# A change to a kernel

A Trainium2 kernel in Tile. Each change is traced through the code before it is run; then its result is given, and at the end why.

## The inputs

From the reference program:

~~~python
D_MODEL = 1024
BATCH = 1
SEQ = 256
DEPTH = 2
D_MLSTM = D_MODEL
N_MLSTM_HEADS = 4
MLSTM_HEAD_DIM = D_MLSTM // N_MLSTM_HEADS
D_CONV = D_MODEL
N_CONV_GROUPS = 8
D_MIX = D_MLSTM + D_CONV
D_IN_PROJ = 2 * D_MLSTM + 2 * D_CONV
MLSTM_CONV_K = 4
CONFORMER_CONV_K = 31
CHUNK = 128
D_FF = 4 * D_MODEL
N_ADA = 6
EPS = 1e-6
DEPTH_2 = 1
MEM_LEN = 256
RMS_EPS = 1e-6
NEG_INF = -1e30
FORCE = 1e6
POOL_WINDOWS = (2, 4, 8, 16)
POOL_GROUPS = len(POOL_WINDOWS)
POOL_GROUP_DIM = D_MODEL // 8
POOL_WIDTH = POOL_GROUPS * POOL_GROUP_DIM
NSA_HEADS = 16
NSA_KV_HEADS = 4
NSA_GROUP = NSA_HEADS // NSA_KV_HEADS
HEAD_DIM = 64
NSA_WIDTH = NSA_HEADS * HEAD_DIM
KV_WIDTH = NSA_KV_HEADS * HEAD_DIM
CMP_LEN = 32
CMP_STRIDE = 16
SEL_BLOCK = 64
N_SELECT = 16
WINDOW = 512
NSA_Q_BLOCK = 64
X_HEADS = 4
X_HEAD_DIM = 128
X_WIDTH = X_HEADS * X_HEAD_DIM
N_BUCKETS = 32
MAX_DISTANCE = 128
PEER_HEADS = 8
N_KEYS = 128
N_EXPERTS = N_KEYS * N_KEYS
PEER_QDIM = 256
PEER_HALF = PEER_QDIM // 2
def setup_inputs(seed=0):
    out = dict(first_inputs(seed))
    for name, value in second_inputs(seed + 1).items():
        if name != "x":
            out[name + "_2"] = value
    return out
def setup_inputs(seed=0):
    import zlib
    import numpy as np
    out = dict(_drawn_inputs(seed))
    spreads = {}
    factors = {'b_conv_m': 5.224,
     'g_mh': 3.716,
     'b_dw': 3.966,
     'g_cn': 2.967,
     'b_cn': 8.0,
     'pe_k_2': 64.0,
     'g_mem_2': 8.0,
     'g_ffn_2': 5.874,
     'rel_bias_2': 3.061,
     'pool_scale_2': 3.895}
    for name, (base, spread) in spreads.items():
        noise = np.random.default_rng([zlib.crc32(name.encode()), seed]).standard_normal(out[name].shape)
        drawn = base * np.exp(spread * noise) if base else spread * noise
        out[name] = __import__('jax').numpy.asarray(drawn.astype(out[name].dtype))
    for name, factor in factors.items():
        out[name] = (out[name] * factor).astype(out[name].dtype)
    return out
~~~

## The kernel

This version passes the check below. Parts that the changes do not touch are left out, as marked.

~~~python
import math
from contextlib import ExitStack
import concourse.bass as bass
import concourse.tile as tile
from concourse import mybir
from concourse._compat import with_exitstack
F32 = mybir.dt.float32
F32R = mybir.dt.float32r
U32 = mybir.dt.uint32
AF = mybir.ActivationFunctionType
OP = mybir.AluOpType
PSUM = bass.MemoryType.PSUM
P = 128
T = 256
D = 1024
KC = 8
# ... lines 17 to 26 left out
        COLS[_n, _l] = (NCOL, _w)
        NCOL += _w
for _n, _w in (("c", 8), ("g_mix_2", 8), ("pool_scale_2", 4), ("g_mem_2", 8), ("g_ffn_2", 8), ("g_final_2", 8)):
    COLS[_n] = (NCOL, _w)
    NCOL += _w
CONST = {}
NCONST = 0
for _n, _w in (("ident", 128), ("sel_i", 128), ("sel_f", 128), ("sel_b", 512), ("diag", 32), ("has", 1), ("rcnt", 64)):
    CONST[_n] = (NCONST, _w)
    NCONST += _w
class Stream:
    RAW, HI, LO = 4, 4, 3
    def __init__(self, nc, pool):
        self.nc, self.pool = nc, pool
        self.units = []
        self.n_dma = self.n_hi = self.n_lo = self.n_use = 0
        self.raw, self.hi, self.lo = {}, {}, {}
# ... lines 44 to 51 stand in the diff
                t = self.pool.tile([P, KC, P], F32, name="wraw", tag="wraw", bufs=self.RAW)
                nc.sync.dma_start(t, self.units[self.n_dma])
                self.raw[self.n_dma] = t
# ... lines 55 to 67 stand in the diff
                self.n_lo += 1
                moved = True
            if not moved:
                break
    def next(self):
        self.pump()
        i = self.n_use
        assert i < self.n_lo
        self.n_use += 1
        return self.hi.pop(i), self.lo.pop(i)
@with_exitstack
def build(ctx: ExitStack, tc: tile.TileContext, A, out, stop=None):
# ... lines 80 to 85 stand in the diff
    sm = ctx.enter_context(tc.tile_pool(name="sm", bufs=2))
    ps = ctx.enter_context(tc.tile_pool(name="ps", bufs=1, space=PSUM))
    dram = ctx.enter_context(tc.tile_pool(name="dram", bufs=1, space=bass.MemoryType.DRAM))
    b1_stack = ExitStack()
    b1 = b1_stack.enter_context(tc.tile_pool(name="b1", bufs=1))
    def big(name, shape=(P, KC, T), dt=F32):
        return act.tile(list(shape), dt, name=name, tag="act")
    def small(name, n=T, bufs=2):
        return sm.tile([P, n], F32, name=name, tag=name, bufs=bufs)
    def mm_bank():
        return ps.tile([P, 512], F32, name="mm", tag="mm", bufs=2)
    def aux_bank():
        return ps.tile([P, 512], F32, name="aux", tag="aux", bufs=2)
    def acc_bank():
        return ps.tile([P, 512], F32, name="acc", tag="acc", bufs=4)
    mm = nc.tensor.matmul
    sc = nc.scalar
# ... lines 103 to 105 left out
    def col(name, l=None, i=0, n=1):
        o, w = COLS[(name, l)] if l is not None else COLS[name]
# ... lines 108 to 118 left out
    ones = {}
    for d in (1, 128, 256):
        ones[d] = const.tile([P, P], F32, name=f"ones{d}")
        nc.gpsimd.memset(ones[d], 1.0 / d)
# ... lines 123 to 132 left out
    def split_chunk(src, hi, lo):
        sc.copy(hi, src)
        pending.append(lambda: ve.tensor_tensor(out=lo, in0=src, in1=hi.bitcast(F32), op=OP.subtract))
    later = []
    def run_later():
        while later:
            later.pop(0)()
    bgq, fillq = [], []
    credit = [0.0]
    def bg(budget):
        credit[0] += budget
        while bgq and credit[0] > 0:
            try:
                credit[0] -= next(bgq[0]) or 1.0
            except StopIteration:
                bgq.pop(0)
        if not bgq:
            credit[0] = 0.0
    def fill(n):
        while n > 0 and fillq:
            try:
                next(fillq[0])
# ... lines 155 to 160 left out
    ws = Stream(nc, wp)
    def three(o, hi, lo, rhs, start, stop):
        xh, xl = rhs
        mm(o, hi, xh, start=start, stop=False)
        mm(o, hi, xl, start=False, stop=False)
        mm(o, lo, xh, start=False, stop=stop)
    def unit(rhs, o, start, stop):
        flush()
        hi, lo = ws.next()
# ... lines 170 to 173 left out
    def unit_pair(rhs, outs):
        flush()
        w = [ws.next() for _ in outs]
# ... lines 177 to 183 left out
    def sum_acc(o, sq, k):
        mm(o[:, :T], ones[1], sq, start=k == 0, stop=k == KC - 1)
    def rstd_of(o):
        r = small("rs_r")
        tab(LNEXP)
        sc.activation(r, o[:, :T], AF.Ln, bias=eps, scale=1.0 / D)
        sc.activation(r, r, AF.Exp, scale=-0.5)
        return r
    def sumsq(src):
        o = aux_bank()
        for k in range(KC):
            q = small("sq", bufs=2)
            sc.activation(q, src[:, k, :], AF.Square)
            sum_acc(o, q, k)
        return o
    def modulated(src, o, scale, shift, pump=False):
        r = rstd_of(o)
        hi, lo = big("h_h", dt=F32R), big("h_l", dt=F32R)
        for k in range(KC):
            t = small("ta", bufs=3)
            ve.tensor_tensor(out=t, in0=src[:, k, :], in1=r, op=OP.mult)
            h = small("tb", bufs=3)
            sc.activation(h, t, AF.Identity, bias=0.0 if shift is None else shift[:, k:k + 1],
# ... lines 207 to 214 stand in the diff
        s = b1.tile([P, KC], F32, name="premod", tag="premod", bufs=2)
        ve.scalar_tensor_tensor(out=s, in0=mods[l][:, isc * 8:isc * 8 + 8], scalar=1.0, in1=col(g, l, n=8),
                                op0=OP.add, op1=OP.mult)
        return s
    def gated(l, g, igt):
# ... lines 220 to 230 stand in the diff
        fill(2)
        o = aux_bank()
        for k in range(KC):
            t = small("ta", bufs=3)
            ve.tensor_tensor(out=t, in0=y[:, k, :], in1=r, op=OP.mult)
            ve.tensor_tensor(out=x[:, k, :], in0=x[:, k, :], in1=t, op=OP.add)
            q = small("sq", bufs=2)
            sc.activation(q, x[:, k, :], AF.Square)
            sum_acc(o, q, k)
            if k % 2:
                fill(1)
        return o
    tab(SILU)
    csil = const.tile([P, KC], F32, name="csil")
    sc.activation(csil, col("c", n=8), AF.Silu)
    crep = const.tile([P, KC, 32], F32, name="crep")
    ve.tensor_copy(crep, csil[:, :, None].to_broadcast([P, KC, 32]))
    mods = [const.tile([P, 48], F32, name=f"mod{l}") for l in range(L1)]
    def ada(l, part, bank, ahead, eng):
        wt = {}
        def load(n):
            if n < 4:
                wt[n] = big("wada", (P, 2, D))
                eng.dma_start(wt[n], A["w_ada"][l, 2 * n * P:2 * (n + 1) * P, part * D:(part + 1) * D].rearrange(
                    "(a p) d -> p a d", a=2))
        for n in range(ahead):
            load(n)
        yield ADA
        o = bank()
        for n in range(4):
            w = wt.pop(n)
            for a in range(2):
                for g in range(4):
                    mm(o[32 * g:32 * g + 32, 0:T], crep[:, 2 * n + a, :], w[:, a, g * T:(g + 1) * T],
                       start=n == 0 and a == 0, stop=n == 3 and a == 1, tile_position=(0, 32 * g))
            load(n + ahead)
            yield ADA
        row = b1.tile([P, 512], F32, name="wide", tag="wide", bufs=3)
        sc.copy(row[:, 0:T], o[:, 0:T])
        yield 1.0
        tr = bank()
        for b in range(2):
            nc.tensor.transpose(tr[:, b * P:(b + 1) * P], row[:, b * P:(b + 1) * P], ident)
        m = mods[l][:, part * 8:(part + 1) * 8]
        src = tr[:, 0:T].rearrange("p (b g r) -> p g b r", b=2, g=4)[:, :, :, 0]
        ve.tensor_tensor(out=m.rearrange("p (g b) -> p g b", b=2), in0=src,
                         in1=col("b_ada", l, part * 8, 8).rearrange("p (g b) -> p g b", b=2), op=OP.add)
        yield 1.0
    rvd = dram.tile([16, 384], F32, name="rvd")
    def bias_rows():
# ... lines 281 to 285 left out
        o = aux_bank()
# ... lines 287 to 291 left out
    def memory_prep():
        mt = big("mem")
        nc.gpsimd.dma_start(mt, A["memT"])
        yield
        o = aux_bank()
        for k in range(KC):
            q = small("sq", bufs=2)
            sc.activation(q, mt[:, k, :], AF.Square)
            later.append(lambda q=q, k=k: sum_acc(o, q, k))
            if k % 2:
                yield
# ... lines 303 to 305 left out
        yield
        for k in range(KC):
            t = small("tb", bufs=3)
# ... lines 309 to 311 left out
            if k % 2:
                yield
        memo["h"] = pairs(hi, lo)
        memo["kv"] = big("mkv", (P, 2, 4, T))
        yield
    def memory_keys():
        for c in range(4):
            o = mm_bank()
            hi, lo = ws.next()
            for k in range(KC):
                three(o[:, :T], hi[:, k, :], lo[:, k, :], memo["h"][k], k == 0, k == KC - 1)
                if k % 2:
                    yield
            sc.copy(memo["kv"][:, 0, c, :], o[:, :T])
    def memory_values():
        outs = [mm_bank(), mm_bank()]
        for _ in token_major(memo["h"], outs, 4, 512):
            yield
        for s in range(2):
            sc.copy(memo["kv"][:, 1, 2 * s:2 * s + 2, :].rearrange("p a b -> p (a b)"), outs[s])
    def token_major(rhs, outs, n_units, n):
        per = 1024 // n
        for u in range(n_units):
            hi, lo = ws.next()
            h2 = hi.rearrange("p a b -> p (a b)")
            l2 = lo.rearrange("p a b -> p (a b)")
            for s in range(2):
                for i in range(per):
# ... lines 340 to 346 left out
                    if n == 512 or i % 2:
                        yield
    if stop is None or stop < 2:
        for l in range(L1 if stop is None else stop + 1):
            for u in range(54):
                ws.add(A["wA"][l, u])
            if l == 1 and stop is None:
                for u in range(4):
                    ws.add(A["wB"][u])
            for u in range(54, 118):
                ws.add(A["wA"][l, u])
    if stop is None or stop >= 2:
        for u in range(4 if stop is None else 0, N_B):
            ws.add(A["wB"][u])
        for j in range(STORE):
            ws.add(A["pu"][j])
        for j in range(P):
            if j + STORE < P:
                ws.add(A["pu"][j + STORE])
            ws.add(A["pv"][:, j, :].rearrange("i (c d) -> i c d", c=KC))
    apad = [b1.tile([P, 288], F32, name=f"apad{i}") for i in range(2)]
    xpad = [b1.tile([P, 3 + T], F32, name=f"xpad{i}") for i in range(3)]
    for t in apad + xpad:
        nc.gpsimd.memset(t, 0.0)
    cvd = [dram.tile([D, 288], F32, name=f"cvd{l}") for l in range(L1)]
    def layer(l, xo):
        h = modulated(x, xo, premod(l, "g_pre_mix", 1), mods[l][:, 0:8], l == 0)
        tab(SILU)
        wg = b1.tile([P, 24, 32], F32, name="wg", tag="wg", bufs=1)
        nc.gpsimd.dma_start(wg, A["wg"][l])
# ... lines 377 to 383 stand in the diff
                return
            r = b1.tile([P, 4, 284], F32, name="cwin", tag="cwin", bufs=2)
            src = cvd[l][:, :]
            for j in range(4):
                nc.sync.dma_start(r[32 * j:32 * j + 32],
                                    bass.AP(tensor=src.tensor, offset=src.offset + c * P * 288 + j,
                                            ap=[[288, 32], [32 * 288, 4], [1, 284]]))
            t = b1.tile([P, 32, 32], F32, name="ctap", tag="ctap", bufs=2)
            nc.gpsimd.tensor_tensor(out=t, in0=col("w_dw", l, c * 32, 32)[:, :, None].to_broadcast([P, 32, 32]),
                                    in1=cc("diag")[:, None, :].to_broadcast([P, 32, 32]), op=OP.mult)
            win[c] = (r, t)
        def conv31(c):
            o = aux_bank()
            r, t = win.pop(c)
            for k in range(8):
                for g in range(4):
                    mm(o[32 * g:32 * g + 32, 0:T], t[:, g * 8 + k, :], r[:, g, 4 * k:4 * k + T], start=k == 0,
                       stop=k == 7, tile_position=(0, 32 * g))
                if k % 2:
                    yield
            conv_load(c + 2)
            sc.activation(cv[:, c, :], o[:, 0:T], AF.Identity, bias=col("b_dw", l, c), scale=0.5)
        def conv_norm(c2):
            mu = aux_bank()
            cp2 = cv[:, 2 * c2:2 * c2 + 2, :].rearrange("p a b -> p (a b)")
            mm(mu, ones[128], cp2, start=True, stop=True)
            ve.tensor_tensor(out=cp2, in0=cp2, in1=mu, op=OP.subtract)
            sq = b1.tile([P, 512], F32, name="wide", tag="wide", bufs=3)
            sc.activation(sq, cp2, AF.Square)
            yield
            mm(mu, ones[128], sq, start=True, stop=True)
            s2 = b1.tile([P, 512], F32, name="wide", tag="wide", bufs=3)
            tab(LNEXP)
            sc.activation(s2, mu, AF.Ln, bias=eps)
            sc.activation(s2, s2, AF.Exp, scale=-0.5)
            ve.tensor_tensor(out=cp2, in0=cp2, in1=s2, op=OP.mult)
            yield
        for c in range(KC):
            ob, oa = mm_bank(), mm_bank()
# ... lines 423 to 426 left out
            sg = small("sg")
            sc.activation(sg, ob[:, :T], AF.Tanh, scale=0.5)
            bg(1)
# ... lines 430 to 432 left out
            ve.scalar_tensor_tensor(out=ap[:, 30:286], in0=sg, scalar=1.0, in1=oa[:, :T], op0=OP.add, op1=OP.mult)
            nc.gpsimd.dma_start(cvd[l][c * P:(c + 1) * P, :], ap)
            bg(1)
# ... lines 436 to 440 left out
        def taps(c):
            t = small("ta", bufs=3)
            xm = xms.pop(c)
            sc.activation(t, xm[:, 0:T], AF.Identity, scale=col("w_conv_m", l, c * 4), bias=col("b_conv_m", l, c))
            for k in range(1, 4):
                ve.scalar_tensor_tensor(out=t, in0=xm[:, k:k + T], scalar=col("w_conv_m", l, c * 4 + k), in1=t,
                                        op0=OP.mult, op1=OP.add)
            return t
        def conv4(c, t):
            xc = small("tb", bufs=3)
# ... lines 451 to 453 left out
        hg = b1.tile([P, KC], F32, name="hg", tag="hg", bufs=2)
        ve.tensor_scalar(hg, col("g_mh", l, n=8), 0.5, None, op0=OP.mult)
        for c in range(KC):
            o = mm_bank()
            unit(h, o[:, :T], True, True)
            xm = xms[c] = xpad[c % 3]
            sc.copy(xm[:, 3:], o[:, :T])
            split_chunk(xm[:, 3:], xmh[:, c, :], xml[:, c, :])
            bg(1)
            if c:
                conv4(c - 1, t)
            o = mm_bank()
            unit(h, o[:, :T], True, True)
            sc.activation(sz[:, c, :], o[:, :T], AF.Tanh, scale=0.5)
            sc.activation(sz[:, c, :], sz[:, c, :], AF.Identity, scale=hg[:, c:c + 1], bias=hg[:, c:c + 1])
            t = taps(c)
# ... lines 470 to 481 stand in the diff
        for hp in range(2):
            hi, lo = ws.next()
# ... lines 484 to 490 stand in the diff
                        wi = (j * 2 + k) * 2
                        wh = hi[:, wi:wi + 2, :].rearrange("p a b -> p (a b)")
                        wl = lo[:, wi:wi + 2, :].rearrange("p a b -> p (a b)")
                        mm(o[:, :T], xh, wh, start=k == 0, stop=False)
                        mm(o[:, :T], xh, wl, start=False, stop=False)
                        mm(o[:, :T], xl, wh, start=False, stop=k == 1)
                    sc.activation(v[:, s, hd, :], o[:, :T], AF.Copy, accum_out=vsum[:, s, hd:hd + 1])
        vT = big("vT")
        def transpose_v(c2):
            o = aux_bank()
            for j in range(2):
                c = 2 * c2 + j
                for s in range(2):
                    nc.tensor.transpose(o[:, j * T + s * P:j * T + (s + 1) * P],
                                        v[:, s, c // 2, (c % 2) * P:(c % 2 + 1) * P], ident)
            ve.tensor_copy(vT[:, 2 * c2:2 * c2 + 2, :].rearrange("p a b -> p (a b)"), o)
        q, kk = big("q"), big("k")
        n = 0
        for dst in (q, kk):
            for hp in range(2):
                hi, lo = ws.next()
# ... lines 512 to 518 stand in the diff
                                  (xch[:, hd * 2 + k, :], xcl[:, hd * 2 + k, :]), k == 0, k == 1)
                        sc.copy(dst[:, hd * 2 + m, :], o[:, :T])
                transpose_v(n)
                n += 1
        go = aux_bank()
        for i in (4, 5, 2, 3, 0, 1):
            for g in range(4):
                n = i * 4 + g
                src = (q, kk, vT)[n // 8][:, n % 8, :]
                mm(go[32 * g:32 * g + 32, :T], wg[:, n, :], src, start=i == 4, stop=i == 1,
                   tile_position=(0, 32 * g))
# ... lines 530 to 536 stand in the diff
        fg, ig, ft = rows[:, 1, :], rows[:, 2, :], rows[:, 3, :]
        bcum, rr, mx, emt = rows[:, 4, :], rows[:, 5, :], rows[:, 6, :], rows[:, 7, :]
        tab(LNEXP)
        sc.activation(ft, gp[:, 0:T], AF.Abs, bias=col("b_gf", l))
        sc.activation(ft, ft, AF.Exp, scale=-1.0)
        sc.activation(ft, ft, AF.Ln, bias=1.0)
        ve.tensor_scalar(fg, gp[:, 0:T], col("b_gf", l), 0.0, op0=OP.add, op1=OP.min)
        ve.tensor_scalar(ig, gp[:, T:], col("b_gi", l), None, op0=OP.add)
        ss = []
        def scores(hd):
            so = acc_bank()
            ss.append(so)
            for k in range(2):
                kc = hd * 2 + k
                mm(so[:, 0:T], kk[:, kc, 0:P], q[:, kc, :], start=k == 0, stop=k == 1)
            for k in range(2):
                kc = hd * 2 + k
                mm(so[:, T:384], kk[:, kc, P:], q[:, kc, P:], start=k == 0, stop=k == 1)
        for hd in range(4):
            scores(hd)
        ve.tensor_tensor(out=ft, in0=fg, in1=ft, op=OP.subtract)
# ... lines 558 to 564 stand in the diff
        ve.tensor_tensor_scan(mx, one_row, rr, 0.0, op0=OP.mult, op1=OP.max)
        negm = b1.tile([P, 512], F32, name="wide", tag="wide", bufs=3)[:, 0:384]
        ve.tensor_scalar(negm[:, 0:T], mx, -1.0, None, op0=OP.mult)
        ve.tensor_scalar(negm[:, T:], mx[:, P:], -1.0, None, op0=OP.mult)
        rc = b1.tile([P, 2, 4], F32, name="rc", tag="rc", bufs=1)
        ve.tensor_copy(rc, rT[:, 0:T].rearrange("p (s h r) -> p s h r", s=2, h=4)[:, :, :, 0])
# ... lines 571 to 577 stand in the diff
            mm(wb[:, 0:384], cc("sel_b", hd * P, P), negm, start=True, stop=True)
            w = b1.tile([P, 384], F32, name="mw", tag="mw", bufs=2)
            tab(LNEXP)
            sc.activation(w[:, 0:T], wb[:, 0:T], AF.Exp, bias=rc[:, 0, hd:hd + 1])
            sc.activation(w[:, T:], wb[:, T:384], AF.Exp, bias=rc[:, 1, hd:hd + 1])
            for o in (0, T):
                nc.gpsimd.affine_select(w[:, o:o + P], w[:, o:o + P], pattern=[[1, P]], compare_op=OP.is_ge,
                                        fill=0.0, base=0, channel_multiplier=-1)
            wts.append(w)
        weights(0)
        sc.activation(emt, emt, AF.Exp, scale=-1.0)
        den = aux_bank()
        nsb = big("nsb")
        for hd in range(4):
            for s in range(2):
                ve.tensor_scalar(v[:, s, hd, :], v[:, s, hd, :], nv[:, s, hd:hd + 1], None, op0=OP.add)
            sw = b1.tile([P, 384], F32, name="msw", tag="msw", bufs=2)
            ve.scalar_tensor_tensor(out=sw, in0=ss[hd][:, 0:384], scalar=1.0 / 16, in1=wts[hd], op0=OP.mult,
# ... lines 596 to 602 stand in the diff
                mm(no[:, e * T + P:(e + 1) * T], v[:, 1, hd, e * P:(e + 1) * P], sw[:, T:], start=False, stop=True)
            mm(den[32 * hd:32 * hd + 32, 0:T], ones[1][:, 0:32], sw[:, 0:T], start=True, stop=False,
               tile_position=(0, 32 * hd))
            mm(den[32 * hd:32 * hd + 32, P:T], ones[1][:, 0:32], sw[:, T:], start=False, stop=True,
               tile_position=(0, 32 * hd))
            sq = b1.tile([P, 512], F32, name="wide", tag="wide", bufs=3)
            sc.activation(sq, no, AF.Square)
            ve.tensor_tensor(out=nsb[:, 2 * hd:2 * hd + 2, :], in0=no.rearrange("p (a b) -> p a b", a=2),
                             in1=sz[:, 2 * hd:2 * hd + 2, :], op=OP.mult)
            for e in range(2):
                mm(den[32 * hd:32 * hd + 32, T:], ones[256][:, 0:32], sq[:, e * T:(e + 1) * T], start=e == 0,
                   stop=e == 1, tile_position=(0, 32 * hd))
        dd, vv = rows[:, 0, :], rows[:, 1, :]
        sc.activation(dd, den[:, 0:T], AF.Abs)
        ve.tensor_tensor(out=dd, in0=dd, in1=emt, op=OP.max)
        ve.scalar_tensor_tensor(out=dd, in0=dd, scalar=EPS, in1=dd, op0=OP.mult, op1=OP.mult)
        ve.tensor_tensor(out=vv, in0=den[:, T:], in1=dd, op=OP.add)
        ve.tensor_scalar(vv, vv, 1e18, None, op0=OP.min)
# ... lines 621 to 627 stand in the diff
            mm(o[:, 0:T], cc("sel_b", hd * P, P), vv, start=True, stop=True)
            for e in range(2):
                c = hd * 2 + e
# ... lines 631 to 637 stand in the diff
        accs = [acc_bank() for _ in range(4)]
        yo = [accs[m // 2][:, (m % 2) * T:(m % 2 + 1) * T] for m in range(KC)]
        tab(SILU)
        if l == 1 and stop is None:
            bgq.append(memory_prep())
        for m in range(KC):
            unit(hm, yo[m], m % 2 == 0, False)
            sc.activation(cv[:, m, :], cv[:, m, :], AF.Silu, bias=col("b_cn", l, m), scale=col("g_cn", l, m))
            split_chunk(cv[:, m, :], ah[:, m, :], al[:, m, :])
            bg(1)
        if l == 0:
            fillq.append(ada(0, 5, mm_bank, 4, nc.gpsimd))
            fill(1)
        elif stop is None:
            fillq.append(memory_keys())
# ... lines 653 to 664 stand in the diff
        fill(1000)
        accs = [acc_bank() for _ in range(4)]
        yo = [accs[m // 2][:, (m % 2) * T:(m % 2 + 1) * T] for m in range(KC)]
        so = None
        if l == 0 and stop is None:
            bgq.extend(ada(1, n, aux_bank, 2, nc.gpsimd) for n in (0, 2, 3))
        elif l == 1:
            bgq.append(ada(1, 5, aux_bank, 2, nc.gpsimd))
        def square(c, o, fh, fl):
            r = small("ta", bufs=3)
            sc.activation(r, o, AF.Relu)
            f = small("tb", bufs=3)
            sc.activation(f, r, AF.Square)
            split_chunk(f, fh[:, c, :], fl[:, c, :])
        for kg in range(4):
            fh, fl = big("f_h", dt=F32R), big("f_l", dt=F32R)
            for c in range(KC):
                if kg == 0 and c < 2:
                    if c == 0:
                        o2 = [mm_bank()[:, :T] for _ in range(2)]
                        unit_pair(h, o2)
                    square(c, o2[c], fh, fl)
                    continue
                o = mm_bank()
                unit(h, o[:, :T], True, True)
                square(c, o[:, :T], fh, fl)
                bg(1)
            if kg == 3:
                bg(1000)
# ... lines 694 to 699 stand in the diff
                elif stop is None:
                    fillq.append(memory_values())
            for m in range(KC):
# ... lines 703 to 716 stand in the diff
        for l in range(L1):
            xo = layer(l, xo)
            fill(1000)
            if stop == l:
                break
    else:
        xo = sumsq(x)
    b1_stack.close()
    if stop is not None and stop < 2:
        nc.sync.dma_start(out, x)
        return
    if stop is not None:
        finish(memory_prep())
        flush()
        finish(memory_keys())
        finish(memory_values())
    wk_stack = ctx.enter_context(ExitStack())
    wk = wk_stack.enter_context(tc.tile_pool(name="wk", bufs=1))
# ... lines 735 to 742 left out
    for g2 in range(2):
# ... lines 744 to 746 left out
        tzs.append(tz)
# ... lines 748 to 758 left out
    h = modulated(x, xo, col("g_mix_2", n=8), None)
# ... lines 760 to 762 left out
    def tokens(i, outs):
        tok = wk.tile([P, 4, T], F32, name="tok", tag="st", bufs=2)
# ... lines 765 to 770 left out
        for l2 in range(0, 16, 8):
            ve.tensor_tensor(out=blk[:, l2:l2 + 8],
                             in0=tok[:, :, 2 * l2:2 * l2 + 240].rearrange("p g (c l) -> p l g c", l=16)[:, 0:16:2],
                             in1=pe[:, i, l2:l2 + 8][:, :, None, None].to_broadcast([P, 8, 4, 15]), op=OP.add)
        return blk
    def compress(i, blk):
        o = aux_bank()
# ... lines 778 to 781 left out
        for gp in range(2):
            if i == 0:
                for hf in range(2):
                    r = slice(64 * hf, 64 * hf + 64)
                    ve.tensor_copy(kcz[r, 2 * gp + hf, 0:15], o[r, gp * 15:gp * 15 + 15])
            else:
                ve.tensor_copy(vcx[:, gp, :, 0:15], o[:, None, gp * 15:gp * 15 + 15].to_broadcast([P, 4, 15]))
    def spread_vc():
        tr = aux_bank()
        for gp in range(2):
            nc.tensor.transpose(tr[:, gp * P:(gp + 1) * P], vcx[:, gp].rearrange("p a b -> p (a b)"), ident)
# ... lines 793 to 795 left out
    outs = [mm_bank(), mm_bank()]
    unit_pair(h, [o[:, :T] for o in outs])
    blk_k = tokens(0, outs)
    outs = [mm_bank(), mm_bank()]
# ... lines 800 to 804 left out
    o = mm_bank()
    unit(h, o[:, :T], True, True)
    bgT = small("ta", bufs=3)
    sc.activation(bgT, o[:, :T], AF.Tanh, scale=0.5)
    def spread_gates():
        tr = aux_bank()
        for t in range(2):
            nc.tensor.transpose(tr[:, t * P:(t + 1) * P], bgT[:, t * P:(t + 1) * P], ident)
        ve.tensor_scalar(bgs.rearrange("p t b h -> p t (b h)"),
                         tr[:, 0:T].rearrange("p (t n) -> p t n", t=2)[:, :, 0:48], 1.0, 0.5, op0=OP.add,
                         op1=OP.mult)
        ve.tensor_scalar(bgs[:, 0, 0, :], bgs[:, 0, 0, :], cc("has"), None, op0=OP.mult)
    later.append(spread_gates)
    later.append(lambda: compress(1, blk_v))
    q = big("q")
    for c in range(KC):
        o = mm_bank()
        unit(h, o[:, :T], True, True)
        sc.activation(q[:, c, :], o[:, :T], AF.Copy, scale=0.125)
        if c == 0:
            later.append(spread_vc)
# ... lines 826 to 831 left out
    def cmp_steps(g):
        gp = g // 2
        o = aux_bank()
        for r in range(4):
            mm(o[32 * r:32 * r + 32, 0:T], kcz[:, g, :], q[:, gp * 4 + r, :], start=True, stop=True,
               tile_position=(0, 32 * r))
        s = small("tb", bufs=3)
        sc.copy(s, o[:, 0:T])
        yield
        tr = aux_bank()
# ... lines 842 to 845 left out
        ve.tensor_tensor(out=p.rearrange("p t r c -> p t (r c)"), in0=tr[:, 0:T].rearrange("p (t n) -> p t n", t=2),
                         in1=tcm[:, :, 4 * g:4 * g + 4, :].rearrange("p t r c -> p t (r c)"), op=OP.add)
# ... lines 848 to 852 left out
        yield
        ve.tensor_reduce(m2, p3[:, :, 0:15], axis=mybir.AxisListType.X, op=OP.add)
# ... lines 855 to 857 left out
        yield
        tr = aux_bank()
# ... lines 860 to 862 left out
        yield
    def cmp_all():
        gens = [cmp_steps(g) for g in range(4)]
        for n in range(7):
            for g in range(3, -1, -1):
                if 0 <= n - g < 4:
                    next(gens[g])
            yield
    bgq.append(cmp_all())
    for c in range(4):
        o = mm_bank()
        unit(h, o[:, :T], True, True)
        sc.copy(qx[:, c, :], o[:, :T])
        bg(1)
    for br in range(2):
        for gp in range(2):
            o = mm_bank()
            unit(h, o[:, :T], True, True)
            for hf in range(2):
                r = slice(64 * hf, 64 * hf + 64)
                sc.copy(kz[r, 2 * gp + hf, br * T:(br + 1) * T], o[r, :T])
            bg(1)
    bg(100)
    xo2 = []
    def cross():
        xs = 128 ** -0.5
        pt = big("xpt", (P, 4, 2, T))
        xo2.append(big("xo_hl", (P, 2, 4, T), F32R))
        ps_ = {}
        def c1(t, h2):
            if h2 == 0:
                ps_[t] = (wk.tile([P, 4, T], F32, name="xp", tag="st", bufs=2),
# ... lines 895 to 897 left out
            o = acc_bank()
# ... lines 899 to 908 left out
        def c2(t):
# ... lines 910 to 913 left out
        def c3(t, h2):
            p = ps_[t][0]
            tr = aux_bank()
# ... lines 917 to 922 left out
        def c4(hd):
            o = aux_bank()
# ... lines 925 to 929 left out
        yield
        c1(0, 1)
        yield
        c2(0)
        c1(1, 0)
        yield
# ... lines 936 to 938 left out
        yield
        c2(1)
        yield
        c3(1, 0)
        c3(1, 1)
        yield
        for hd in range(0, 4, 2):
            c4(hd)
            c4(hd + 1)
            yield
    bgq.append(cross())
    vt = wk.tile([P, 2, 2, T], F32, name="vt")
    for br in range(2):
        vo = [mm_bank(), mm_bank()]
# ... lines 953 to 957 left out
        bg(2)
    def att_scores(u):
        g, tch, rp = u
        gp = g // 2
        ns = T if tch else P
        st = wk.tile([P, 2, 2, ns], F32, name="st", tag="st", bufs=2)
        for i in range(2):
            hd = g * 4 + rp * 2 + i
            o = acc_bank()
            rhs = kz[:, g, :].rearrange("p (b s) -> p b s", b=2)[:, :, 0:ns]
            mm(o[:, 0:2 * ns], q[:, gp * 4 + rp * 2 + i, tch * P:(tch + 1) * P], rhs, start=True, stop=True)
            tz = tzs[hd // 8][:, hd % 8, ns - 1::-1]
            ve.tensor_tensor(out=st[:, i], in0=o[:, 0:2 * ns].rearrange("p (b s) -> p b s", b=2),
                             in1=tz[:, None, :].to_broadcast([P, 2, ns]), op=OP.add)
        s4 = st.rearrange("p i b s -> p (i b) s")
# ... lines 973 to 979 left out
        return st, f
    def att_scale(u, st, f):
        g, tch, rp = u
        s4 = st.rearrange("p i b s -> p (i b) s")
# ... lines 984 to 989 left out
    def att_transpose(u, st):
# ... lines 991 to 993 left out
        for b2 in range(nb):
            tr = aux_bank()
            for j in range(2):
                br, sb = (b2, j) if nb == 2 else (j, 0)
                for i in range(2):
                    nc.tensor.transpose(tr[:, (j * 2 + i) * P:(j * 2 + i + 1) * P], st[:, i, br, sb * P:(sb + 1) * P],
# ... lines 1000 to 1003 left out
    def att_values(u, pt):
        g, tch, rp = u
        nb = 2 if tch else 1
        gp, hf = g // 2, g % 2
        r = slice(64 * hf, 64 * hf + 64)
        o = acc_bank()
# ... lines 1010 to 1016 left out
        c = gp * 4 + rp * 2
        o2 = o[r, 0:T].rearrange("p (i t) -> p i t", i=2)
        split_chunk(o2, onhl[0][r, c:c + 2, tch * P:(tch + 1) * P], onhl[1][r, c:c + 2, tch * P:(tch + 1) * P])
    def attention():
# ... lines 1021 to 1024 left out
        for i in range(n + 2):
# ... lines 1026 to 1029 left out
            yield
# ... lines 1031 to 1034 left out
            yield
    pl2 = big("pl_hl", (P, 2, 4, T), F32R)
    plh, pll = pl2[:, 0], pl2[:, 1]
    def pool_mix(g, pl):
        o = mm_bank()
        mm(o[:, :T], wgrp[:, g, :], pl, start=True, stop=True)
        t = small("tb", bufs=3)
        sc.activation(t, o[:, :T], AF.Copy, scale=col("pool_scale_2", i=g))
        split_chunk(t, plh[:, g, :], pll[:, g, :])
    for g in range(4):
        o = mm_bank()
# ... lines 1046 to 1050 left out
        while d < w:
            b = small("pa", 16 + T, bufs=2)
            ve.tensor_tensor(out=b[:, d:], in0=a[:, d:], in1=a[:, 0:16 + T - d], op=OP.add)
# ... lines 1054 to 1056 left out
        pl = small("ta", bufs=3)
# ... lines 1058 to 1061 left out
        later.append(lambda g=g, pl=pl: pool_mix(g, pl))
        bg(2)
    bg(1000)
    bgq.append(attention())
    mg = big("mg")
    def merge(br, c, y):
        o = mm_bank()
        unit(h, o[:, :T], True, True)
        sg = small("sg")
        sc.activation(sg, o[:, :T], AF.Tanh, scale=0.5)
        bg(1)
        o = mm_bank()
        flush()
        y(o[:, :T], c)
        if br == 0:
            ve.scalar_tensor_tensor(out=mg[:, c, :], in0=sg, scalar=1.0, in1=o[:, :T], op0=OP.add, op1=OP.mult)
        else:
            t = small("ta", bufs=3)
            ve.scalar_tensor_tensor(out=t, in0=sg, scalar=1.0, in1=o[:, :T], op0=OP.add, op1=OP.mult)
            ve.tensor_tensor(out=mg[:, c, :], in0=mg[:, c, :], in1=t, op=OP.add)
    half = {}
    def y_half(rh, rl, key):
        def f(o, c):
            if c % 2 == 0:
                half[key] = ws.next()
            hi, lo = half[key]
            for k in range(4):
                n = (c % 2) * 4 + k
                three(o, hi[:, n, :], lo[:, n, :], (rh[:, k, :], rl[:, k, :]), k == 0, k == 3)
        return f
    for c in range(KC):
        merge(0, c, y_half(plh, pll, "pool"))
        bg(1)
    for c in range(KC):
        merge(2, c, y_half(xo2[0][:, 0], xo2[0][:, 1], "mem"))
        bg(1)
    bg(10000)
    on = pairs(*onhl)
    mgh, mgl = big("mg_h", dt=F32R), big("mg_l", dt=F32R)
    for c in range(KC):
        merge(1, c, lambda o, c: unit(on, o, True, True))
        split_chunk(mg[:, c, :], mgh[:, c, :], mgl[:, c, :])
# ... lines 1104 to 1112 stand in the diff
    for c in range(KC):
        if c < 2:
            o = outs[c]
        else:
            o = mm_bank()
            unit(mgp, o[:, :T], True, True)
        project(c, o)
    run_later()
    if stop == 2:
        nc.sync.dma_start(out, x)
        return
    wk_stack.close()
    pp = ctx.enter_context(tc.tile_pool(name="pp", bufs=1))
    h = modulated(x, xo, col("g_ffn_2", n=8), None)
    sk = big("sk", (P, 16, P))
    nc.sync.dma_start(sk, A["sk"])
    iota = pp.tile([P, P], F32, name="iota")
# ... lines 1130 to 1132 left out
    icol, jcol, gcol = [pp.tile([P, T], F32, name=n) for n in ("icol", "jcol", "gcol")]
# ... lines 1134 to 1140 left out
    def keys(grp, t, bank):
        for i in range(4):
            hp = grp * 4 + i
            top16(bank[:, i * P:(i + 1) * P], sv[:, t, hp, :], iu[:, t, hp, :])
            yield 1.7
    def route(t):
# ... lines 1147 to 1152 left out
        ve.tensor_tensor(out=cand, in0=s2[:, :, 0, :, None].to_broadcast([P, 8, 16, 16]),
                         in1=s2[:, :, 1, None, :].to_broadcast([P, 8, 16, 16]), op=OP.add)
        best = pp.tile([P, 8, 16], F32, name="best", tag="best", bufs=1)
        pos = pp.tile([P, 2, 8, 16], U32, name="pos", tag="pos", bufs=1)
        yield 2.7
        for hd in range(8):
            top16(cand[:, hd].rearrange("p a b -> p (a b)"), best[:, hd, :], pos[:, 0, hd, :])
            yield 2.4
# ... lines 1161 to 1169 left out
        ve.tensor_reduce(sm8, best, axis=X, op=OP.add)
        ve.reciprocal(sm8, sm8)
        ve.tensor_tensor(out=best, in0=best, in1=sm8[:, :, None].to_broadcast([P, 8, 16]), op=OP.mult)
        yield 2.0
        dst = [best.rearrange("p h k -> p (h k)")]
        for s in range(2):
# ... lines 1176 to 1179 left out
            yield 2.4
            ve.tensor_tensor(out=eq, in0=eq, in1=f2[:, :, s, None, :].to_broadcast([P, 8, 16, 16]), op=OP.mult)
            yield 2.4
            ids = pf[:, s].rearrange("p h k -> p (h k)")
            ve.tensor_reduce(ids, eq.rearrange("p h k a -> p (h k) a"), axis=X, op=OP.add)
            dst.append(ids)
            yield 2.4
        tr = aux_bank()
        for n, d in enumerate(dst):
            nc.tensor.transpose(tr[:, n * P:(n + 1) * P], d, ident)
        for n, d in enumerate((gcol, icol, jcol)):
            ve.tensor_copy(d[:, t * P:(t + 1) * P], tr[:, n * P:(n + 1) * P])
        yield
# ... lines 1193 to 1195 left out
    def onehots(b):
        oa = pp.tile([P, NB, P], F32, name="oa", tag="oa", bufs=2)
        ob = pp.tile([P, NB, P], F32, name="ob", tag="ob", bufs=2)
        for i in range(NB):
            t = b * NB + i
            ve.tensor_scalar(oa[:, i, :], iota, icol[:, t:t + 1], None, op0=OP.is_equal)
            ve.tensor_scalar(ob[:, i, :], iota, jcol[:, t:t + 1], gcol[:, t:t + 1], op0=OP.is_equal, op1=OP.mult)
# ... lines 1203 to 1209 left out
    def weights():
        nxt = onehots(0)
        stg = None
        for b in range(T // NB):
# ... lines 1214 to 1216 left out
            o = aux_bank()
# ... lines 1218 to 1224 left out
            yield WCOST
        load_w(0)
    ws.sub = nc.gpsimd
    gens = []
    for grp in range(4):
        while any(g.gi_frame is not None for g in gens[:max(0, 2 * grp - 2)]):
            bg(1)
        banks = [acc_bank(), acc_bank()]
        for i in range(4):
            hp = grp * 4 + i
            o = mm_bank()
            unit(h, o[:, :T], True, True)
            qc = small("ta", bufs=3)
# ... lines 1238 to 1241 left out
            later.append(score)
            bg(KBUD)
        def select(grp=grp, banks=banks):
            for t in range(2):
                g = keys(grp, t, banks[t])
                gens.append(g)
                bgq.append(g)
        later.append(select)
    later.append(lambda: bgq.extend([route(0), route(1), weights()]))
# ... lines 1251 to 1254 left out
    def u_unit(j):
        o = mm_bank()
        unit(h, o[:, :T], True, True)
        return o
    for j in range(STORE):
        o = u_unit(j)
        sc.activation(slot(j), o[:, :T], AF.Gelu)
        bg(UBUD)
    bg(10000)
    ws.sub = nc.vector
    def weighted(j):
# ... lines 1266 to 1268 left out
        g = small("ta", bufs=3)
# ... lines 1270 to 1278 left out
    accs = [acc_bank() for _ in range(4)]
    yo = [accs[m // 2][:, (m % 2) * T:(m % 2 + 1) * T] for m in range(KC)]
    nxt = split(weighted(0))
    for j in range(P):
# ... lines 1283 to 1287 left out
        hi, lo = ws.next()
        if g is not None:
            nxt = split(g)
        for c in range(KC):
            mm(yo[c], hi[:, c, :], gh, start=j == 0 and c % 2 == 0, stop=False)
            mm(yo[c], lo[:, c, :], gh, start=False, stop=False)
            mm(yo[c], hi[:, c, :], gl, start=False, stop=j == P - 1 and c % 2 == 1)
    xo = aux_bank()
    for c in range(KC):
        ve.tensor_tensor(out=x[:, c, :], in0=x[:, c, :], in1=yo[c], op=OP.add)
        sq = small("sq", bufs=2)
        sc.activation(sq, x[:, c, :], AF.Square)
        sum_acc(xo, sq, c)
    r = rstd_of(xo)
# ... lines 1302 to 1306 left out
def layout(inp):
# ... lines 1308 to 1314 left out
    def put(name, l, a):
        o, w = COLS[(name, l)] if l is not None else COLS[name]
# ... lines 1317 to 1389 left out
    for br, y in ((0, yp), (2, ym)):
        for c in range(8):
            units.append(tm[br * 8 + c][None])
            if c % 2 == 0:
                units.append(y[c // 2][None])
# ... lines 1395 to 1428 left out
~~~

## The check

Each version is built for the chip and then run in the instruction-level simulator with its race detector on. The run must end, and the outputs must be finite and agree with the reference within bounds. A version can fail by a data race, a semaphore race, a deadlock, NaN or inf, wrong values, a read of memory that it has not written, or a refusal by the build. The simulator fills memory that was never written with NaN and refuses most reads of bytes that still belong to an earlier tile. Tile gives a tile its slot at its first write; tiles of one tag take their slots in the order in which the code first writes them, while other ready work may be reordered; a deadlock over slots is found when the kernel is built.

## Change 1, to the kernel above

~~~diff
--- before.py
+++ after.py
@@ -44,8 +44,9 @@
         self.sub = nc.vector
     def add(self, ap):
         self.units.append(ap)
-    def pump(self):
+    def pump(self, ahead=None):
         nc, n = self.nc, len(self.units)
+        a_hi, a_lo = (self.HI, self.LO) if ahead is None else (ahead, ahead)
         while True:
             moved = False
             while self.n_dma < n and self.n_dma < self.n_lo + self.RAW:
@@ -55,13 +56,13 @@
                 self.n_dma += 1
                 moved = True
             i = self.n_hi
-            if i < self.n_dma and i < self.n_use + self.HI:
+            if i < self.n_dma and i < self.n_use + a_hi:
                 self.hi[i] = self.pool.tile([P, KC, P], F32R, name="whi", tag="whi", bufs=self.HI)
                 nc.scalar.copy(self.hi[i], self.raw[i])
                 self.n_hi += 1
                 moved = True
             i = self.n_lo
-            if i < self.n_hi and i < self.n_use + self.LO:
+            if i < self.n_hi and i < self.n_use + a_lo:
                 self.lo[i] = self.pool.tile([P, KC, P], F32R, name="wlo", tag="wlo", bufs=self.LO)
                 self.sub.tensor_tensor(out=self.lo[i], in0=self.raw.pop(i), in1=self.hi[i].bitcast(F32),
                                        op=OP.subtract)
@@ -80,6 +81,7 @@
     nc = tc.nc
     ctx.enter_context(tc.manual_schedule())
     ADA = 2.8
+    B = (2, 5, 4, 3, 8, 2)
     const = ctx.enter_context(tc.tile_pool(name="const", bufs=1))
     wp = ctx.enter_context(tc.tile_pool(name="wp", bufs=1))
     act = ctx.enter_context(tc.tile_pool(name="act", bufs=11))
@@ -207,8 +209,8 @@
                           scale=scale[:, k:k + 1])
             flush()
             split_chunk(h, hi[:, k, :], lo[:, k, :])
-            if pump and k == 0:
-                ws.pump()
+            if pump and k < 2:
+                ws.pump(k + 1)
         fill(2)
         return pairs(hi, lo)
     def premod(l, g, isc):
@@ -220,11 +222,18 @@
         s = b1.tile([P, KC], F32, name="gated", tag="gated", bufs=2)
         ve.tensor_tensor(out=s, in0=mods[l][:, igt * 8:igt * 8 + 8], in1=col(g, l, n=8), op=OP.mult)
         return s
-    def evict_y(o, y, k, gcol, so):
-        q = small("sq", bufs=2)
+    def sum_squares(o, so, k, st):
+        if k == 0:
+            st["acc"] = small("sqa", bufs=1)
+        q = st["acc"] if k == 0 else small("sq", bufs=2)
         sc.activation(q, o, AF.Square)
+        if 0 < k < 6:
+            nc.gpsimd.tensor_tensor(out=st["acc"], in0=st["acc"], in1=q, op=OP.add)
+        if k >= 5:
+            later.append(lambda: mm(so[:, :T], ones[1], st["acc"] if k == 5 else q, start=k == 5, stop=k == 7))
+    def evict_y(o, y, k, gcol, so, st):
+        sum_squares(o, so, k, st)
         sc.activation(y[:, k, :], o, AF.Identity, scale=gcol[:, k:k + 1])
-        later.append(lambda: sum_acc(so, q, k))
     def residual(y, so):
         run_later()
         r = rstd_of(so)
@@ -377,7 +386,7 @@
         if l == 0:
             bgq.extend(ada(0, n, acc_bank, 2, nc.gpsimd) for n in (2, 3))
         else:
-            bgq.append(ada(1, 4, acc_bank, 2, nc.gpsimd))
+            bgq.append(ada(1, 4, aux_bank, 2, nc.gpsimd))
         win = {}
         def conv_load(c):
             if c >= KC:
@@ -470,12 +479,20 @@
             bg(1)
         conv4(KC - 1, t)
         cv = big("cv")
-        for c in range(KC):
-            bgq.append(conv31(c))
-            if c % 2:
-                bgq.append(conv_norm(c // 2))
+        def conv_all():
+            todo = []
+            for c2 in range(5):
+                gens = [conv31(2 * c2 + i) for i in range(2)] if c2 < 4 else []
+                for n in range(10 if gens else 3):
+                    for g in gens[n // 5:n // 5 + 1]:
+                        next(g, None)
+                    if todo and n % 2 == 0:
+                        next(todo[0], None)
+                    yield
+                todo = [conv_norm(c2)]
+        bgq.append(conv_all())
         if l == 0:
-            bgq.append(ada(0, 4, acc_bank, 2, nc.gpsimd))
+            bgq.append(ada(0, 4, aux_bank, 2, nc.gpsimd))
         flush()
         v = big("v", (P, 2, 4, 256))
         vsum = b1.tile([P, 2, 4], F32, name="vsum", tag="vsum", bufs=1)
@@ -484,7 +501,7 @@
             for j in range(2):
                 hd = 2 * hp + j
                 for s in range(2):
-                    o = mm_bank()
+                    o = acc_bank()
                     for k in range(2):
                         xh = xmh[:, hd * 2 + k, s * P:(s + 1) * P]
                         xl = xml[:, hd * 2 + k, s * P:(s + 1) * P]
@@ -512,7 +529,7 @@
                 for j in range(2):
                     hd = 2 * hp + j
                     for m in range(2):
-                        o = mm_bank()
+                        o = acc_bank()
                         for k in range(2):
                             wi = (j * 2 + k) * 2 + m
                             three(o[:, :T], hi[:, wi, :], lo[:, wi, :],
@@ -530,7 +547,7 @@
         rows = big("rows")
         gsb = rows[:, 0, :]
         ve.tensor_copy(gsb, go[:, :T])
-        bg(1)
+        bg(B[0])
         gp = aux_bank()
         mm(gp[:, 0:T], cc("sel_f"), gsb, start=True, stop=True)
         mm(gp[:, T:], cc("sel_i"), gsb, start=True, stop=True)
@@ -558,7 +575,7 @@
         one_row = ones[1][:, 0:1].to_broadcast([P, T])
         ve.tensor_tensor_scan(bcum, one_row, ft, 0.0, op0=OP.mult, op1=OP.add)
         ve.tensor_tensor(out=rr, in0=ig, in1=bcum, op=OP.subtract)
-        bg(2)
+        bg(B[1])
         rT = aux_bank()
         for s in range(2):
             nc.tensor.transpose(rT[:, s * P:(s + 1) * P], rr[:, s * P:(s + 1) * P], ident)
@@ -571,7 +588,7 @@
         ve.tensor_tensor(out=emt, in0=bcum, in1=mx, op=OP.add)
         nv = b1.tile([P, 2, 4], F32, name="nv", tag="nv", bufs=1)
         ve.tensor_scalar(nv, vsum, -1.0 / 256, None, op0=OP.mult)
-        bg(2)
+        bg(B[2])
         wts = []
         def weights(hd):
             wb = mm_bank()
@@ -596,7 +613,7 @@
                                     op1=OP.mult)
             if hd < 3:
                 weights(hd + 1)
-            bg(1)
+            bg(B[3])
             no = acc_bank()
             for e in range(2):
                 mm(no[:, e * T:(e + 1) * T], v[:, 0, hd, e * P:(e + 1) * P], sw[:, 0:T], start=True, stop=False)
@@ -621,7 +638,7 @@
         tab(LNEXP)
         sc.activation(vv, vv, AF.Ln)
         sc.activation(vv, vv, AF.Exp, scale=-0.5)
-        bg(4)
+        bg(B[4])
         hmh, hml = big("hm_h", dt=F32R), big("hm_l", dt=F32R)
         for hd in range(4):
             o = acc_bank()
@@ -631,7 +648,7 @@
                 ve.tensor_tensor(out=nsb[:, c, :], in0=nsb[:, c, :], in1=o[:, 0:T], op=OP.mult)
                 flush()
                 split_chunk(nsb[:, c, :], hmh[:, c, :], hml[:, c, :])
-            bg(1)
+            bg(B[5])
         bg(10000)
         ah, al = big("a_h", dt=F32R), big("a_l", dt=F32R)
         hm = pairs(hmh, hml)
@@ -653,12 +670,13 @@
         gc = gated(l, "g_post_mix", 2)
         y = big("y")
         so = aux_bank()
+        st = {}
         for m in range(KC):
             unit(pairs(ah, al), yo[m], False, m % 2 == 1)
             bg(1)
             if m % 2:
-                evict_y(yo[m - 1], y, m - 1, gc, so)
-                evict_y(yo[m], y, m, gc, so)
+                evict_y(yo[m - 1], y, m - 1, gc, so, st)
+                evict_y(yo[m], y, m, gc, so, st)
         bg(1000)
         xo = residual(y, so)
         h = modulated(x, xo, premod(l, "g_pre_mlp", 4), mods[l][:, 24:32])
@@ -694,6 +712,7 @@
                 gc = gated(l, "g_post_mlp", 5)
                 y = big("y")
                 so = aux_bank()
+                st = {}
                 if l == 0:
                     fillq.append(ada(1, 1, mm_bank, 4, nc.gpsimd))
                     fill(1)
@@ -703,14 +722,15 @@
                 unit(pairs(fh, fl), yo[m], kg == 0 and m % 2 == 0, kg == 3 and m % 2 == 1)
                 bg(1)
                 if kg == 3 and m % 2:
-                    evict_y(yo[m - 1], y, m - 1, gc, so)
-                    evict_y(yo[m], y, m, gc, so)
+                    evict_y(yo[m - 1], y, m - 1, gc, so, st)
+                    evict_y(yo[m], y, m, gc, so, st)
         return residual(y, so)
     bias_rows()
     if stop is None or stop < 2:
         parts = [ada(0, n, mm_bank, 4, nc.sync) for n in (1, 0)]
         for g in parts:
             next(g)
+        ws.pump(0)
         xo = sumsq(x)
         for g in parts:
             finish(g)
@@ -1104,9 +1124,8 @@
     xo = aux_bank()
     def project(c, o):
         ve.scalar_tensor_tensor(out=x[:, c, :], in0=o[:, :T], scalar=0.5, in1=x[:, c, :], op0=OP.mult, op1=OP.add)
-        sq = small("sq", bufs=2)
-        sc.activation(sq, x[:, c, :], AF.Square)
-        later.append(lambda: sum_acc(xo, sq, c))
+        sum_squares(x[:, c, :], xo, c, sst)
+    sst = {}
     mgp = pairs(mgh, mgl)
     outs = [mm_bank(), mm_bank()]
     unit_pair(mgp, [o[:, :T] for o in outs])
~~~

### Trace

1. The hunks in order:
 - `Stream.pump(ahead)` limits the `whi`/`wlo` look-ahead.
 - `B` is a tuple of six background budgets.
 - `modulated` pumps at k=0 and k=1 with limits 1 and 2.
 - `sum_squares` adds tag `sqa` (1 KiB per partition, bufs=1), GpSimd adds, and three matmuls into `so` instead of eight.
 - `ada(1,4)` and `ada(0,4)` move from the `acc` tag to `aux`.
 - `conv_all` interleaves `conv31` and `conv_norm`, both on `aux` (bufs=2).
 - The v, q and k projections move from `mm` to `acc` (bufs=4).
 - The `bg` budgets become 2, 5, 4, 3 (four times), 8, 2 (four times).
 - `ws.pump(0)` runs before `sumsq(x)`.
 - `project` uses `sum_squares` with `sst`.

2. `pump(0)`: the DMA loop still stops at `self.n_lo + self.RAW`, so four `wraw` loads go into four slots. With `a_hi = 0`, `0 < 0` is false, so nothing is split. `pump(1)` splits unit 0 and `pump(2)` unit 1. Later `next()` calls `pump()` with the full limits, so unit `i` exists before `assert i < self.n_lo`. Nothing is lost here.

3. `sum_squares`: k=0 writes the square to `acc`. For k=1..5 `q` goes to `sq` and GpSimd adds it, with both operands in SBUF. The source `o` may be PSUM, but only ScalarE reads it; the Trainium skill's rule that GpSimd cannot access PSUM holds. At k=5 the queued matmul reads `acc` with start=True; k=6 and k=7 read their own `q`, stop at 7. That covers 0..5, 6 and 7 once each. Each call has its own `k` and `q`, so the lambdas bind correctly. `sst = {}` stands before the first `project` call. The two `sq` slots hold q6 and q7 until `run_later()`. In layer 1, `memory_prep` also uses `sq`, but its sum part lies within the first eight `bg(1)` calls, well before k=6. Sound.

4. v, q and k on `acc`: each bank is written and evicted by one `sc.activation` or `sc.copy` before reuse. At the first projection the earlier layer-0 `ada` parts on `acc` have had 32 visible credits against a cost of 2 × (5 × 2.8 + 2) = 32. Then `scores` takes four `acc` banks; `no` is a fifth, but `sw` has already read `ss[hd]`, its last reader, which frees one. The counts fit.

5. `conv_all` by hand. `conv31` takes five `next` calls (yields at k=1,3,5,7, then the eviction), so its `aux` tile lives from n=0 to n=4 or n=5 to n=9. `conv_norm` takes its `mu` tile at n=0 and last reads it at n=2, in the `AF.Ln`. For `c2` ≥ 1, after n=0 and n=1 two `aux` tiles are therefore open across a `yield`: one `conv31` tile and `mu`. The tag has two slots. Question: does the main code hold an `aux` tile at such a moment?

6. The budgets in layer 1. `ada(1,4)` costs 16 and the visible loops before it give 32, so `bgq` empties and `credit[0] = 0.0`. Each `yield` of `conv_all` costs 1. No `bg` stands in the v, q and k loops, so `transpose_v` and `go` meet no open background tile.
 - `bg(2)`: c2=0, n=0,1. Open: conv31(0). Then `gp` makes two.
 - `bg(5)`: n=2..6. conv31(0) closes, conv31(1) opens; `gp` was already last read for `ig`. Then `rT` makes two; the copy to `rc` closes it.
 - `bg(4)`: n=7,8,9, then c2=1 n=0. Open: conv31(2) and mu(0). `weights(0)` uses `mm`, so this holds.

7. The head loop. `den = aux_bank()` is first written after the first `bg(B[3])`, and last read after the loop (`in0=den[:, T:]`).
 - hd=0, `bg(3)`: c2=1 n=1,2,3. mu(0) closes at n=2. Then `den` is written: conv31(2) and `den`, two.
 - hd=1: n=4,5,6. conv31(2) closes, conv31(3) opens. Two.
 - hd=2: n=7,8,9. conv31(3) closes. Only `den` is open.
 - hd=3: c2=2 n=0,1,2. By then 2+5+4+9 = 20 steps are spent, and step 21 is c2=2, n=0. `next(g, None)` starts conv31(4), which takes the second slot. In the same step `next(todo[0], None)` starts conv_norm(1), whose `mm(mu, ones[128], cp2, ...)` needs a third slot.

8. Can either holder finish before that matmul? conv31(4) is at k=1; its remaining matmuls follow in later steps and its eviction at n=4. `den` still lacks the hd=3 matmuls, written after this `bg`, and its two reads after the loop. All of these need TensorE instructions that the code writes after the blocked one. The Trainium skill says MATMULs start and complete in program order. `tc.manual_schedule()` is entered, which suggests the written order is kept. If so, TensorE waits for a slot that only its own later instructions can free.

9. Could reordering rescue it? Hoisting the rest of conv31(4) above the `mu` matmul would free a slot; whether `manual_schedule` allows that is not shown. The hand-built `pending`, `later` and `bg` queues, and the visible peaks of two `aux` in the old sequential `conv31`/`conv_norm` code, point to written order.

10. Layer 0: the two `ada` parts cost 32 against 32 visible credits, so conv_all starts at about zero credit and step 21 falls in the same place. Left-out lines before it could only add credit.

11. Remaining: tag `wide` (bufs=3) holds `negm`, the norm's `sq` and one of `s2` or the loop's `sq`; three at most. The last norm runs in the c2=4 pass of three steps, so all four norms are finished by the end of `bg(10000)`. Values look unchanged.

12. Weighing: the arithmetic and the new operands hold. The one serious finding is a third live `aux` tile at hd=3, with `den` and conv31(4) both waiting on later TensorE work. The forecast is a slot deadlock, found at the build; the remaining doubt is whether the builder reorders TensorE work.

Verdict before the run: it deadlocks (chance of passing: 27 in 100).

### Result

The version deadlocked.

~~~text
DeadlockException: Deadlock detected!
Tile ctap_2225 (needed by I-2226, InstTensorTensor from kernel.py::401) is waiting for a slot of tag 'ctap' (without tag= or offset=, a tile's tag is its name) of pool 'b1' (bufs=2); all of that tag's slots are held by ctap_2075, ctap_2139.
Tile aux_2167 (needed by I-2168, InstMatmult from kernel.py::418) is waiting for a slot of tag 'aux' (without tag= or offset=, a tile's tag is its name) of pool 'ps' (bufs=2); all of that tag's slots are held by aux_2005, aux_2158.
Tile cwin_2220 (needed by I-2221, InstDMACopy from kernel.py::397) is waiting for a slot of tag 'cwin' (without tag= or offset=, a tile's tag is its name) of pool 'b1' (bufs=2); all of that tag's slots are held by cwin_2070, cwin_2134.
If the tiles on a line above must be live at the same time, raise bufs= for their tag or give some of them another tag.
  line 1444, in kernel: with tile.TileContext(nc) as tc:
~~~

## Trying a fix

Step 7 found it: `aux_2167` is the `mu` tile at line 418, `aux_2158` the just opened conv31(4), `aux_2005` is `den`; `cwin_2220` and `ctap_2225` only wait behind them. The repair must take `den` off `aux`; `mm` has a spare slot, `acc` has none.

~~~diff
--- before.py
+++ after.py
@@ -604,5 +604,5 @@
         weights(0)
         sc.activation(emt, emt, AF.Exp, scale=-1.0)
-        den = aux_bank()
+        den = mm_bank()
         nsb = big("nsb")
         for hd in range(4):
~~~

Inside the head loop `aux` then carries only one conv31 tile and one `mu`, which fit two slots at every phase. On `mm`, `den` takes one slot until its reads before `bg(B[4])`; each `wb` is read by its two exponentials before the next needs a slot, so the other suffices. No PSUM bank is added. The remaining risk is a second fault hidden behind the deadlock, such as a later `aux` clash; a pass is likely. Chance of passing: 84 in 100.

The patched version passed the check.

The run confirms that moving `den` alone clears the deadlock and that no second fault was hidden behind it; the patched version was not run on a chip. The patch cures the fault for the check and keeps every hunk of the change. Moving `den` is one repair, not the only one: by the printed budgets, two steps instead of three at each `bg(B[3])` would move step 21 past the last read of `den`. The patch gives up an overlap: from the first write of `den`, which comes after `weights(1)`, `wb` has one `mm` slot instead of two, so the `wb` of heads 2 and 3 each wait for both exponentials of the one before. By the printed budgets, `gp` and `rT` fit on `aux` as they stand.

## Why change 1 failed

The deciding rule comes from the code and the message: `aux` has `bufs=2`, and a waiting tile gets a slot only when a holder's last access can be ordered before it. Here both holders still need matmuls written after the blocked one.

In the kernel before the change, separate `bgq` entries ran `conv31` to its end before the next entry started, so `den` and one background tile fitted the two slots.

On a chip. The build stops while the instructions are being ordered, so no program exists and nothing reaches a chip.

The trace in hindsight. Step 7 decided it: a recount of the budgets gives the same 21st step, c2=2, n=0, and the same trio of `den`, conv31(4) and `mu`. Step 5 is too wide for `c2` = 4, where no `conv31` generator is left and `mu` is the only background tile on `aux`; the verdict does not rest on that pass. Steps 4, 6 and 10 rested partly on visible credits around left-out lines, and step 8 guessed from `manual_schedule` that the written order stands. The result settles that doubt: no reordering freed a slot. The pass of the patched version, which moves `den` and nothing else, bears out step 7 and the answer that it gives to the question of step 5. The trace did not foresee the `cwin` and `ctap` waits, which went away with the same patch. It named no second fault, and none showed.

To carry over. When background generators that ran one after another are interleaved, count the tiles of their shared tag that are live at each `yield` and inside each step, then add every foreground tile of that tag that has had its first write and is still to be written or read after the `bg` call. Step the budgets by hand to find the trip on which the sum exceeds `bufs`. Such a trip is a deadlock only where no holder's last access can be ordered before the blocked write; otherwise the new tile just waits, as the first `no` does for the slot of `ss[0]`.
